# A change to a kernel

A Trainium2 kernel in raw Bass. Each change is traced through the code before it is run; then its result is given, and at the end why.

## The inputs

From the reference program:

~~~python
D_MODEL = 1024
BATCH = 1
SEQ = 512
DEPTH = 2
N_MIXERS = 2
N_A_LAYERS = (DEPTH + 1) // 2
N_B_LAYERS = DEPTH // 2
DIL_CONFIGS = ((128, 1), (512, 4), (2048, 16))
N_GROUPS = len(DIL_CONFIGS)
A_HEADS = 8
A_HEAD_DIM = 128
A_WIDTH = A_HEADS * A_HEAD_DIM
A_QKV_COLS = 3 * N_GROUPS * A_WIDTH
B_HEADS = 8
Q_LORA = 256
KV_LORA = 128
NOPE_DIM = 128
ROPE_DIM = 64
V_DIM = 128
QK_DIM = NOPE_DIM + ROPE_DIM
B_IN_COLS = Q_LORA + KV_LORA + ROPE_DIM
D_FF = 4 * D_MODEL
ROPE_THETA = 10000.0
EPS = 1e-6
Q_BLOCK = 128
NEG_FILL = -1e30
DEPTH_2 = 1
D_MIX = D_MODEL
D_ATTN = D_MIX // 2
D_LRU = D_MIX - D_ATTN
HEAD_DIM = 64
V_DIM_2 = 2 * HEAD_DIM
N_ATTN_HEADS = D_ATTN // V_DIM_2
N_LRU_BLOCKS = 8
LRU_BLOCK = D_LRU // N_LRU_BLOCKS
CONV_WIDTH = 4
CONV_PAD = (CONV_WIDTH // 2, CONV_WIDTH - 1 - CONV_WIDTH // 2)
LRU_C = 8.0
MIX_IN = 3 * D_ATTN + 2 * D_LRU
D_FF_2 = ((8 * D_MODEL // 3 + 127) // 128) * 128
N_SUB = 3
_first_inputs = second_inputs
def setup_inputs(seed=0):
    out = dict(first_inputs(seed))
    for name, value in second_inputs(seed + 1).items():
        if name != "x":
            out[name + "_2"] = value
    return out
def setup_inputs(seed=0):
    import zlib
    import numpy as np
    out = dict(_drawn_inputs(seed))
    spreads = {}
    factors = {'norm_mix': 3.663,
     'a_q_gain': 8.0,
     'a_k_gain': 8.0,
     'b_q_a_gain': 8.0,
     'b_kv_a_gain': 4.324,
     'b_q_gain': 8.0,
     'b_k_gain': 8.0,
     'b_ada_2': 4.08,
     'norm_g_2': 4.033,
     'lru_lambda_2': 25.167,
     'conv_w_2': 5.209,
     'conv_b_2': 8.0,
     'lru_w_gate_2': 5.924,
     'lru_b_gate_2': 8.0}
    for name, (base, spread) in spreads.items():
        noise = np.random.default_rng([zlib.crc32(name.encode()), seed]).standard_normal(out[name].shape)
        drawn = base * np.exp(spread * noise) if base else spread * noise
        out[name] = __import__('jax').numpy.asarray(drawn.astype(out[name].dtype))
    for name, factor in factors.items():
        out[name] = (out[name] * factor).astype(out[name].dtype)
    return out
~~~

## The kernel

This version passes the check below. Parts that the changes do not touch are left out, as marked.

~~~python
from contextlib import ExitStack
import numpy as np
import concourse.bass as bass
from concourse import mybir
F32 = mybir.dt.float32
F32R = mybir.dt.float32r
I32 = mybir.dt.int32
ALU = mybir.AluOpType
ACT = mybir.ActivationFunctionType
AX = mybir.AxisListType
P = 128
T = 512
RES = 4
D = 1024
KT = D // P
UNIT = KT * P
EPS = 1e-6
HEADS = 8
# ... lines 19 to 29 left out
A_UNITS = HEADS * 9
U_A = 0
U_AO = U_A + A_UNITS
# ... lines 33 to 40 left out
U_MI = U_S1 + 2 * 3 * HALF
U_MO = U_MI + 20
# ... lines 43 to 54 left out
def slot(u):
    if u < R2:
        return u % 3
    if u < R3:
        return (u - R2) % 4
    return ((R3 - R2) % 4 + (u - R3) % 3) % 4
# ... lines 61 to 76 left out
def build(nc, stream, x_in, cols_in, crow_in, lam_in, pos_in, ada_in, gate_in, rope_in, consts_in, mask_in, out, stop="all"):
    with ExitStack() as ctx:
# ... lines 79 to 98 left out
        w_hi = fixed("w_hi", [P, 4, UNIT], F32R)
        w_lo = fixed("w_lo", [P, 4, UNIT], F32R)
# ... lines 101 to 111 left out
        a_oh = at("a_oh", [P, HEADS, T], arena, F32R)
        a_ol = at("a_ol", [P, HEADS, T], arena + 16 * KB, F32R)
        a_qk = at("a_qk", [P, 2, 5, T], arena + 32 * KB)
        a_mask = at("a_mask", [P, RES, T], arena + 52 * KB)
        a_pt = at("a_pt", [P, RES, T], arena + 60 * KB)
        a_cos = at("a_cos", [P, T], arena + 68 * KB)
        a_sin = at("a_sin", [P, T], arena + 70 * KB)
        a_raw = at("a_raw", [P, 2, T], arena + 72 * KB)
# ... lines 120 to 187 left out
        def bank(b, n=512, o=0):
            return psum[:, b, o:o + n]
        S = {}
# ... lines 191 to 210 left out
        def after(name, idx):
            v = idx + 1 + CREDIT.get(name, 0)
            return S[name], (max(v, 0) if isinstance(v, int) else v)
# ... lines 214 to 221 left out
        def tile_of(t, sl, w):
            return t[:, sl, w * P:(w + 1) * P]
# ... lines 224 to 244 left out
        def sum_event(nn, last=True):
# ... lines 246 to 267 left out
        def _(sp):
            def load_unit(u, sl, use0):
                sp.wait_ge(*after("lo", u - 3))
# ... lines 271 to 294 left out
            def ffn_loads(layer):
                sp.wait_ge(*after(("A_oL", "B_oL")[layer], HEADS - 1))
# ... lines 297 to 323 left out
        def _(pe):
            credits(pe, "mm", "A_T", "A_PV")
            def mm3(o, whi, wlo, xh, xl, start, stop, read=pairs):
                xh, xl = read(xh), read(xl)
                nc.tensor.matmul(o, whi, xh, start=start, stop=False)
                nc.tensor.matmul(o, whi, xl, start=False, stop=False)
                return nc.tensor.matmul(o, wlo, xh, start=False, stop=stop)
            def unit(u, sl, o, xh, xl, ready=None):
                pe.wait_ge(*after("lo", u))
                for k in range(KT):
                    if ready:
                        pe.wait_ge(*ready(k))
                    last = mm3(o, tile_of(w_hi, sl, k), tile_of(w_lo, sl, k), xh[:, k, :], xl[:, k, :], k == 0, k == KT - 1)
                last.then_inc(S["mm"], 1)
            def unit_pair(u, slots, outs, xh, xl, ready, turn=range(KT)):
                pe.wait_ge(*after("lo", u + 1))
                for k in turn:
                    pe.wait_ge(*ready(k))
                    for sl, o in zip(slots, outs):
                        last = mm3(o, tile_of(w_hi, sl, k), tile_of(w_lo, sl, k), xh[:, k, :], xl[:, k, :], k == turn[0], k == turn[-1])
                        if k == turn[-1]:
                            last.then_inc(S["mm"], 1)
# ... lines 346 to 352 left out
            def collected_first(kind, nn):
                pe.wait_ge(*collected(kind, nn, 6))
                nc.tensor.matmul(bank(7), ones[:], nrm[:, 0, :], start=True, stop=False).then_inc(S[kind + "_ms"], 1)
            def collected_last(kind, nn):
                pe.wait_ge(*after(kind + "_sq", 8 * nn + 7))
                nc.tensor.matmul(bank(7), ones[:], sq[:, 1, :], start=False, stop=True).then_inc(S[kind + "_ms"], 1)
# ... lines 359 to 371 left out
            def transposes(src, o, n):
                for b in range(n):
                    last = nc.tensor.transpose(o[:, b * P:(b + 1) * P], src[:, b * P:(b + 1) * P], ident[:])
                return last
            def a_post(h, j, par):
                if j == 0:
                    pe.wait_ge(*after("A_V", 3 * h - 1))
                elif j <= 6:
                    pe.wait_ge(*after("A_ln", 6 * h + j - 1))
                else:
                    pe.wait_ge(*after("A_V", 3 * h + j - 7))
                if j < 6:
                    pe.wait_ge(*after("A_sl", 6 * h + j))
                    c = slice((j % 2) * T, (j % 2 + 1) * T)
                    nc.tensor.matmul(bank(7), ones_r[:], pairs(w_hi[:, 3, c]), start=True, stop=False)
                    nc.tensor.matmul(bank(7), ones_r[:], pairs(w_lo[:, 3, c]), start=False, stop=True).then_inc(S["A_ms"], 1)
                else:
                    pe.wait_ge(*after("A_evac", 9 * h + j))
                    transposes(a_vc if j == 6 else a_raw[:, (par + j) % 2, :], bank(7), RES).then_inc(S["A_vt"], 1)
            def a_scores(g, r0, par):
                q = a_qk[:, par, :, :]
                if r0 == 0:
                    pe.wait_ge(*after("A_rope", 6 * g + 5))
                pe.wait_ge(*after("A_mx", 4 * g + r0 - 1))
                for r in (r0, r0 + 1):
                    for t in range(4):
                        nc.tensor.matmul(psum[32 * t:32 * t + 32, 2 + r % 2, 0:256], q[:, 0, r * P + 32 * t:r * P + 32 * t + 32],
                                         a_k0[:, par, t * P:t * P + 256], start=True, stop=True)
                for r in (r0, r0 + 1):
                    b = 2 + r % 2
                    c = slice(r * P, (r + 1) * P)
                    nc.tensor.matmul(bank(b, P, 256), q[:, 1, c], q[:, 3, c], start=True, stop=True)
                    nc.tensor.matmul(bank(b, P, 384), q[:, 2, c], q[:, 4, c], start=True, stop=True).then_inc(S["A_S"], 1)
            def a_transposes(g, r):
                m = 4 * g + r
                pe.wait_ge(*after("A_p", 2 * m + 1))
                pe.wait_ge(*after("A_pt", m - 2))
                transposes(a_s[:, r % 2, :], bank(4 + r % 2), 4).then_inc(S["A_T"], 1)
            def a_values(g, r):
                m = 4 * g + r
                pe.wait_ge(*after("A_pt", m))
                if r == 0:
                    pe.wait_ge(*after("A_V", 3 * g + 2))
                    pe.wait_ge(*after("A_oL", g - 1))
                for b in (1, 2):
                    last = nc.tensor.matmul(bank(6, P, r * P), a_v[:, b, r * P:(r + 1) * P], a_pt[:, r, (b + 1) * P:(b + 2) * P],
                                            start=(r == 0 and b == 1), stop=(r == 3 and b == 2), skip_group_check=True)
                if r == 3:
                    out = bank(6).rearrange("p (r i) -> p r i", r=RES)
                    for t in range(4):
                        for c in range(2):
                            u = (t + c) % 4
                            last = nc.tensor.matmul(out[:, :, 32 * t:32 * t + 32], a_v[:, 0, u * P:(u + 1) * P],
                                                    a_pt[:, :, c * P + 32 * t:c * P + 32 * t + 32],
                                                    start=False, stop=(c == 1), skip_group_check=True)
                last.then_inc(S["A_PV"], 1)
            def a_head(h, par, project=True, attend=True):
                for j in range(9):
                    n = 9 * h + j
                    if project:
                        pe.wait_ge(*after("A_evac", n - 2))
                        unit(U_A + n, j % 3, bank((par + j) % 2), h_hi, h_lo)
                        if j >= 1:
                            a_post(h, j - 1, par)
                    if attend:
                        if j == 0:
                            a_post(h - 1, 8, 1 - par)
                        if j in (0, 2):
                            a_scores(h - 1, j, 1 - par)
                        if j in (2, 4):
                            a_transposes(h - 1, j - 2)
                            a_transposes(h - 1, j - 1)
# ... lines 444 to 452 stand in the diff
                if kind == "Y":
                    collected_sums(kind, nn)
            def ffn(layer, i, first=False, last=False):
                u0 = (U_F0, U_F1)[layer]
                c = 4 * layer + i
                for j in range(16):
                    if first and j in (0, 2):
                        pe.wait_ge(*after("R_x", 8 * layer + 5 + j))
                    if j < 4:
                        pe.wait_ge(*after("F_x", 8 * c + j - 4))
# ... lines 463 to 466 left out
                    sl = slot(u0 + j)
                    if j == 1:
                        unit_pair(u0 + 16 * i, (slot(u0), sl), (bank(0), bank(1)), *FFN_IN[layer], norm_ready(1 + 2 * layer))
                        if first:
                            collected_sums("N", 1 + 2 * layer)
                    elif 2 <= j < 8:
                        unit(u0 + 16 * i + j, sl, bank(j % 4), *FFN_IN[layer])
                    elif j == 9:
                        unit_pair(u0 + 16 * i + 8, (slot(u0 + 8), sl), (bank(0), bank(1)), f_hi, f_lo,
                                  lambda k: after("F_lo", 8 * c + k))
                    elif j >= 10:
                        unit(u0 + 16 * i + j, sl, bank(j % 4), f_hi, f_lo)
                if last and layer == 1:
                    collected_sums("N", 4)
                    idle_before(4)
            def swiglu(ph, half):
                u0 = (U_S1, U_S2)[ph] + 33 * half
                c = 2 * ph + half
                for n in range(30):
# ... lines 486 to 493 left out
                    if n < 2:
                        if n == 1:
                            unit_pair(u0, (slot(u0), slot(u0 + 1)), (bank(0), bank(1)), h_hi, h_lo, norm_ready((4, 6)[ph]))
                        continue
                    if n < 22:
                        unit(u0 + n, slot(u0 + n), o, h_hi, h_lo)
                        continue
                    d = n - 22
                    for k in range(HALF):
                        w = HALF * d + k
                        u = u0 + 22 + w // KT
                        if w % KT == 0:
                            pe.wait_ge(*after("lo", u))
                        if d == 0:
                            pe.wait_ge(*after("Sw_lo", HALF * c + k))
                        m = mm3(o, tile_of(w_hi, slot(u), w % KT), tile_of(w_lo, slot(u), w % KT),
                                s_hi[:, k, :], s_lo[:, k, :], k == 0, k == HALF - 1)
                        if w % KT == KT - 1:
                            m.then_inc(S["mm"], 1)
# ... lines 513 to 518 left out
            def first_sum(j, free):
                pe.wait_ge(*free)
                pe.wait_ge(*after("A_sl", j))
                c = slice((j % 2) * T, (j % 2 + 1) * T)
                nc.tensor.matmul(bank(7), ones_r[:], pairs(w_hi[:, 3, c]), start=True, stop=False)
                nc.tensor.matmul(bank(7), ones_r[:], pairs(w_lo[:, 3, c]), start=False, stop=True).then_inc(S["A_ms"], 1)
            def first_value(p, src, free=None):
                if free is not None:
                    pe.wait_ge(*free)
                pe.wait_ge(*after("A_evac", p))
                transposes(src, bank(6), RES).then_inc(S["A_vt"], 1)
            unit(0, 0, bank(0), a_oh, a_ol, lambda k: after("E_lo", k))
            unit(1, 1, bank(1), a_oh, a_ol)
            pe.wait_ge(S["par_in"], 32)
            collected_sums("N", 0)
            unit(2, 2, bank(2), a_oh, a_ol)
            pe.wait_ge(*after("pre_v", 0))
            nc.tensor.matmul(bank(5, 2), ones[0:64, :], small[0:64, 12:14], start=True, stop=True).then_inc(S["pre_p"], 1)
            unit_pair(3, (0, 1), (bank(3), bank(4)), h_hi, h_lo, norm_ready(0))
            first_sum(0, after("N_ln", 0))
            pe.wait_ge(*after("pre_a", 0))
            unit(5, 2, bank(5), h_hi, h_lo)
            pe.wait_ge(S["tab_in"], 16 * 4)
            first_value(0, a_vc)
            first_sum(1, after("A_ln", 0))
            pe.wait_ge(*after("A_evac", 0))
            unit(6, 0, bank(0), h_hi, h_lo)
            first_sum(2, after("A_ln", 1))
            pe.wait_ge(*after("A_evac", 1))
            unit(7, 1, bank(1), h_hi, h_lo)
            first_sum(3, after("A_ln", 2))
            first_sum(4, after("A_ln", 3))
# ... lines 551 to 565 stand in the diff
            ffn(0, FFN_CHUNKS - 1, last=True)
            def b_bank_free(e):
                if e < 20:
                    pe.wait_ge(*(after("BI_ev", e) if e < 4 else b_evacuated(e - 4)))
                elif e < 24:
                    pe.wait_ge(*after("B_qs", e - 20))
                else:
                    pe.wait_ge(*after("B_ql", e - 24))
            def b_key_tile(e):
                b_bank_free(e)
                sl = slot(U_BK)
                return mm3(bank(e % 4), tile_of(w_hi, sl, e), tile_of(w_lo, sl, e), b_lh[:, 0, :], b_ll[:, 0, :], True, True, read=lambda t: t)
            def b_value_tile(e):
# ... lines 579 to 581 left out
                whi, wlo = (w[:, slot(U_BV), half * 512:(half + 1) * 512] for w in (w_hi, w_lo))
# ... lines 583 to 586 left out
            def b_query_tile(e):
                b_bank_free(e)
                for k in range(2):
                    u, w = divmod(2 * (e - 16) + k, KT)
                    sl = slot(U_BQ + u)
                    last = mm3(bank(e % 4), tile_of(w_hi, sl, w), tile_of(w_lo, sl, w), b_lh[:, 1 + k, :], b_ll[:, 1 + k, :],
                               k == 0, k == 1)
                return last
# ... lines 595 to 604 left out
            def b_query_sums(g):
# ... lines 606 to 610 left out
                for t in range(4):
                    last = nc.tensor.matmul(o[32 * t:32 * t + 32, :], ones[:, 0:32], b_sqn[:, t, :], start=False, stop=True,
                                            skip_group_check=True)
                last.then_inc(S["Q_ms"], 1)
# ... lines 615 to 628 left out
            pe.wait_ge(*after("lo", U_BK))
# ... lines 630 to 638 left out
            pe.wait_ge(*after("lo", U_BV))
# ... lines 640 to 644 left out
            for e in range(16, 28):
                if e % 4 == 0:
                    pe.wait_ge(*after("lo", U_BQ + (e - 16) // 4))
# ... lines 648 to 675 left out
            def b_values(m):
# ... lines 677 to 683 left out
                for b in range(RES):
                    last = nc.tensor.matmul(bank(4 + h % 2, P, r * P), b_v[:, b, h * P:(h + 1) * P],
                                            b_pt[:, m % 2, b * P:(b + 1) * P], start=(b == 0), stop=(b == 3))
                last.then_inc(S["B_PV"], 1)
# ... lines 688 to 748 left out
            def c_scores(m):
# ... lines 750 to 752 left out
                for s in range(2):
                    half = slice(64 * s, 64 * s + 64)
                    last = nc.tensor.matmul(bank(2 + s), m_qk[half, hd % 2, 0, r * P:(r + 1) * P], m_qk[half, hd % 2, 1, :],
                                            start=True, stop=True)
                last.then_inc(S["C_S"], 1)
# ... lines 758 to 762 left out
            def c_values(m):
# ... lines 764 to 769 left out
                for b in range(RES):
                    last = nc.tensor.matmul(bank(5 + 2 * (hd % 2), P, r * P), m_v[:, hd % 2, b * P:(b + 1) * P],
                                            m_wt[:, b * P:(b + 1) * P], start=(b == 0), stop=(b == 3))
                last.then_inc(S["C_PV"], 1)
# ... lines 774 to 781 left out
            for n in range(2, 20):
                u = U_MI + n
                pe.wait_ge(*after("M_ev", n - 2))
                pe.wait_ge(*after("lo", u))
                for k in range(KT):
# ... lines 787 to 803 left out
                    last = mm3(bank(n % 2), tile_of(w_hi, slot(u), k), tile_of(w_lo, slot(u), k), h_hi[:, k, :], h_lo[:, k, :],
                               k == 0, k == KT - 1)
                last.then_inc(S["mm"], 1)
# ... lines 807 to 827 left out
        def _(act):
            A = nc.scalar.activation
            def split(u, u0=None, more=0):
                u0 = u if u0 is None else u0
                if u0 >= UNITS:
                    return
                act.wait_ge(S[f"raw{slot(u0)}"], 16 * (slot_use(u0) + more + 1))
                act.wait_ge(*after("mm", slot_before(u) if isinstance(u, int) else u - 3))
                A(w_hi[:, slot(u0), :], raw[:, slot(u0), :], ACT.Copy).then_inc(S["hi"], 1)
            def squares(nn, k, src, ready):
                act.wait_ge(*ready)
# ... lines 839 to 841 left out
            def collected_squares(kind, nn, k, src, ready):
                act.wait_ge(*ready)
                if k >= 2:
                    act.wait_ge(*collected(kind, nn, max(k - 2, 1)))
# ... lines 846 to 849 left out
                A(sq[:, k % 2, :], src, ACT.Square).then_inc(S[kind + "_sq"], 1)
# ... lines 851 to 854 left out
            def inverse_root(src, dst, width, ln, lnv, rs, power=-0.5, parted=False):
                to, by = (stored(dst), by_parity(src)) if parted else (dst, src)
                A(to, by, ACT.Ln, bias=col("eps"), scale=1.0 / width).then_inc(S[ln], 1)
                act.wait_ge(*after(ln, lnv))
                A(dst, dst, ACT.Exp, scale=power).then_inc(S[rs], 1)
            def norm(nn, free, shift=None):
                act.wait_ge(*after("N_ms", sum_event(nn)))
                inverse_root(bank(7), rst[:, 0, :], D, "N_ln", nn, "N_rst", parted=True)
                if free is not None:
                    act.wait_ge(*after("mm", free))
                for k in range(KT):
                    act.wait_ge(*scaled(nn, k))
                    if shift is None:
                        A(h_hi[:, k, :], nrm[:, k % 2, :], ACT.Copy).then_inc(S["N_hi"], 1)
                    else:
                        A(h_hi[:, k, :], nrm[:, k % 2, :], ACT.Identity, bias=shift(k)).then_inc(S["N_hi"], 1)
            def gained_high(k, gain, to=h_hi):
                A(stored(to[:, k, :]), by_parity(x[:, k, :]), ACT.Copy, scale=gain).then_inc(S["N_hi"], 1)
            def a_head(h, par, project=True, attend=True, h0=0):
                more = (h - h0) * 3
                for j in range(9):
                    n = 9 * h + j
                    if project:
                        split(U_A + n + 2, U_A + 9 * h0 + j + 2, more)
                        act.wait_ge(*after("mm", U_A + n))
                        if j < 2:
                            act.wait_ge(*after("A_vt", 3 * h - 2 + j))
                        elif j == 6:
                            act.wait_ge(*after("A_vt", 3 * h - 3))
                        else:
                            act.wait_ge(*after("A_qn", 6 * h + min(j - 2, 5)))
                        if j == 6:
                            v = bank((par + j) % 2).rearrange("p (r i) -> p r i", r=RES)
                            A(a_vc[:, 64:T].rearrange("p (i r) -> p r i", r=RES), v[:, :, 0:112], ACT.Copy)
                            A(a_vc[:, 0:64].rearrange("p (i r) -> p r i", r=RES), v[:, :, 112:128], ACT.Copy).then_inc(S["A_evac"], 1)
                        else:
                            if j < 6:
                                q = 6 * h + j
                                act.wait_ge(*after("A_ms", q - 2))
                                A(stored(sq[:, j % 2, :]), by_parity(bank((par + j) % 2)), ACT.Square).then_inc(S["A_sq"], 1)
                            A(a_raw[:, (par + j) % 2, :], bank((par + j) % 2), ACT.Copy).then_inc(S["A_evac"], 1)
                        if j < 6:
                            act.wait_ge(*after("A_sq", q))
                            A(w_hi[:, 3, (j % 2) * T:(j % 2 + 1) * T], sq[:, j % 2, :], ACT.Copy).then_inc(S["A_sh"], 1)
                        if 1 <= j < 7:
                            q = 6 * h + j - 1
                            act.wait_ge(*after("A_ms", q))
                            act.wait_ge(*after("A_qn", q - 2))
                            inverse_root(bank(7), rst[:, (j - 1) % 2, :], P, "A_ln", q, "A_rst")
                    if attend:
                        g = h - 1
                        for s in range(2):
                            if j in (0, 2):
                                act.wait_ge(*after("A_mx", 4 * g + j + s))
                                A(a_s[:, s, :], a_s[:, s, :], ACT.Exp, bias=small[:, s:1 + s], scale=-1.0,
                                  accum_out=small[:, 4 + s:5 + s]).then_inc(S["A_exp"], 1)
                            if j in (2, 4):
                                m = 4 * g + j - 2 + s
                                act.wait_ge(*after("A_T", m))
                                act.wait_ge(*after("A_PV", 4 * g - 1))
                                A(a_pt[:, j - 2 + s, :], bank(4 + s), ACT.Copy).then_inc(S["A_pt"], 1)
                        if j == 7:
                            act.wait_ge(*after("A_PV", 4 * g + 3))
                            A(a_oh[:, bass.ds(g, 1), :].rearrange("p a (c n) -> p (a c) n", c=2), by_parity(bank(6)), ACT.Copy).then_inc(S["A_oH"], 1)
            def outward(u0, rx, nn):
                for o in range(KT):
                    split(u0 + o + 2)
                    if o >= 1:
                        collected_squares("N", nn, o - 1, x[:, o - 1, :], after(rx[0], rx[1] + o - 1))
                        gained_high(o - 1, col("norm_ffn", 4 * (nn - 1) + o - 1), FFN_IN[nn // 2][0])
                collected_squares("N", nn, 7, x[:, 7, :], after(rx[0], rx[1] + 7))
                gained_high(7, col("norm_ffn", 4 * (nn - 1) + 7), FFN_IN[nn // 2][0])
# ... lines 927 to 929 left out
            def ffn(layer, i, first=False, last=False):
                u0 = (U_F0, U_F1)[layer]
                c = 4 * layer + i
                for j in range(16):
# ... lines 934 to 942 left out
                    if j < 8:
                        act.wait_ge(*after("mm", u))
                        act.wait_ge(*after("F_s", 8 * c + j - 2))
                        A(stored(f_r[:, j % 2, :]), by_parity(bank(j % 4)), ACT.Relu).then_inc(S["F_r"], 1)
                    if 1 <= j < 9:
                        act.wait_ge(*after("F_s", 8 * c + j - 1))
                        if j == 1:
                            act.wait_ge(*after("mm", u0 + 16 * i - 1))
                        A(f_hi[:, j - 1, :], f_s[:, (j - 1) % 2, :], ACT.Copy).then_inc(S["F_hi"], 1)
# ... lines 952 to 955 left out
                if last:
                    collected_squares("N", 2 + 2 * layer, 7, x[:, 7, :], after("F_x", 8 * c + 7))
                    if layer == 0:
                        gained_high(7, col("norm_mix", 15))
            def swiglu(ph, half):
                u0 = (U_S1, U_S2)[ph] + 33 * half
                c = 2 * ph + half
                act.preload_act_table_set("silu_and_others")
                for j in range(33):
                    split(u0 + j + 2)
                    if j < 22 and j % 2 == 0:
                        q = HALF * c + j // 2
                        act.wait_ge(*after("mm", u0 + j))
                        act.wait_ge(*after("Sw_s", q - 2))
                        A(stored(s_g[:, q % 2, :]), by_parity(bank(j % 6)), ACT.Silu).then_inc(S["Sw_g"], 1)
                    if 2 <= j <= 22 and j % 2 == 0:
                        q = HALF * c + j // 2 - 1
                        act.wait_ge(*after("Sw_s", q))
                        if j == 2 and c > 0:
                            act.wait_ge(*after("mm", u0 - 1))
                        A(s_hi[:, j // 2 - 1, :], s_s[:, q % 2, :], ACT.Copy).then_inc(S["Sw_hi"], 1)
                    if half == 1 and j == 22:
                        act.preload_act_table_set("natural_log_exp_and_others")
# ... lines 979 to 987 left out
            def post_norm(yy, nn):
                act.wait_ge(*after("Y_ms", 2 * yy + 1))
                inverse_root(bank(7), rst[:, 1, :], D, "Y_ln", yy, "Y_rst")
                if nn is not None:
# ... lines 992 to 994 left out
            act.preload_act_table_set("natural_log_exp_and_others")
            act.wait_ge(S["col_in"], 16)
            def first_high(k):
                act.wait_ge(S[f"x_in{k // 4}"], 16)
                A(stored(a_oh[:, k, :]), by_parity(x[:, k, :]), ACT.Copy, scale=col("norm_mix", k)).then_inc(S["E_hi"], 1)
            def first_square(k):
                collected_squares("N", 0, k, x[:, k, :], (S[f"x_in{k // 4}"], 16))
            def first_split(j):
                act.wait_ge(*after("A_evac", j + 1))
                act.wait_ge(*after("A_ms", j - 2))
# ... lines 1005 to 1014 stand in the diff
                inverse_root(bank(7), rst[:, j % 2, :], P, "A_ln", j, "A_rst")
            for k in range(4):
                first_high(k)
            split(0)
            for k in range(2):
                first_square(k)
            for k in range(4, KT):
                first_high(k)
            split(1)
            for k in range(2, KT):
                first_square(k)
            split(2)
            split(3)
            act.wait_ge(*after("N_ms", sum_event(0)))
            inverse_root(bank(7), a_s[:, 0, :], D, "N_ln", 0, "N_rst")
            split(4)
            act.wait_ge(S["par_in"], 32)
            A(ones_r[:], ones[:], ACT.Copy)
            for k in range(KT):
                act.wait_ge(*scaled(0, k))
                A(h_hi[:, k, :], nrm[:, k % 2, :], ACT.Copy).then_inc(S["N_hi"], 1)
                if k == 3:
                    first_split(0)
            first_split(1)
            act.wait_ge(*after("pre_v", 0))
            act.wait_ge(*after("pre_p", 0))
            A(small[:, 14:16], bank(5, 2), ACT.Exp).then_inc(S["pre_a"], 1)
            split(5)
            first_root(0)
            for j in range(2, 6):
                first_evac(j, j + 1, (0, 0, 3, 4, 5, 0)[j], j - 2)
# ... lines 1046 to 1055 stand in the diff
            a_head(7, 1, h0=7)
            a_head(8, 0, project=False)
            outward(U_AO, ("R_x", 0), 1)
            split(U_F0 + 2)
            split(U_F0 + 3)
            condition(0)
            lam = COLS["lru_lambda"][0]
            A(small[:, 16:24], cols[:, lam:lam + 8], ACT.Abs).then_inc(S["pre_a"], 1)
            act.wait_ge(*after("pre_a", 1))
            A(small[:, 24:32], small[:, 16:24], ACT.Exp, scale=-1.0).then_inc(S["pre_a"], 1)
            ffn(0, 0, first=True)
# ... lines 1067 to 1070 left out
            ffn(0, FFN_CHUNKS - 1, last=True)
            def b_latent_square(n, src, s, free):
                act.wait_ge(*after("BI_ev", src))
                act.wait_ge(*free)
                A(sq[:, s, :], b_lat[:, src, :], ACT.Square).then_inc(S["BI_sq"], 1)
            def b_latent_high(t):
                act.wait_ge(*after("BI_s", t))
                A(b_lh[:, t, :], nrm[:, t % 2, :], ACT.Copy).then_inc(S["BI_hi"], 1)
            def b_evac(e):
# ... lines 1080 to 1085 left out
                A(dst, bank(e % 4), ACT.Copy).then_inc(S["B_ea"], 1)
            def b_query_rope(c):
                e = 16 + c
                act.wait_ge(*b_out(e))
                A(b_qr[:, c, :], bank(e % 4), ACT.Copy, scale=col("b_q_gain", 1)).then_inc(S["B_qg"], 1)
                A(b_sqr[:, c, :], bank(e % 4), ACT.Square).then_inc(S["B_qs"], 1)
            def b_query_nope(h):
                e = 20 + h
                act.wait_ge(*b_out(e))
                A(h_hi[:, h, :], bank(e % 4), ACT.Copy)
# ... lines 1096 to 1117 left out
            def b_key_high(h):
# ... lines 1119 to 1125 left out
                A(b_kh[:, par, :], nrm[:, 0, :], ACT.Copy).then_inc(S["P_hi"], 1)
                act.wait_ge(*after("P_s", 2 * h + 1))
                A(b_krh[:, par, :], nrm[:, 1, :], ACT.Copy).then_inc(S["P_hi"], 1)
                act.wait_ge(*after("B_rp", 1 + h // 2))
                A(b_qs[half, par, :], b_qr[half, h // 2, :], ACT.Copy).then_inc(S["P_qh"], 1)
# ... lines 1131 to 1137 left out
            A(b_kr[:], b_lat[:, 1, :], ACT.Copy, scale=col("b_k_gain", 1)).then_inc(S["B_kg"], 1)
# ... lines 1139 to 1182 left out
            def b_copy(m):
# ... lines 1184 to 1186 left out
                A(b_pt[:, m % 2, :], bank(2 + m % 2), ACT.Copy).then_inc(S["B_pt"], 1)
            def b_output(h):
                act.wait_ge(*after("B_PV", 4 * h + 3))
                A(stored(h_hi[:, h, :]), by_parity(bank(4 + h % 2)), ACT.Copy).then_inc(S["B_oH"], 1)
# ... lines 1191 to 1229 left out
            def m_evac(n):
                act.wait_ge(*after("mm", U_MI + n))
                if n < 4:
                    dst = m_xr[:, n, 2:2 + T].rearrange("p (i r) -> p r i", r=RES)
                    A(dst, bank(n % 2).rearrange("p (r i) -> p r i", r=RES), ACT.Copy).then_inc(S["M_ev"], 1)
                elif n < 16:
# ... lines 1236 to 1242 left out
                    A(m_tmp[:, n % 2, :], bank(n % 2), ACT.Copy, scale=-C_SCALE if (n - 4) % 3 == 0 else 1.0).then_inc(S["M_ev"], 1)
                else:
                    act.wait_ge(*after("M_h", n - 16))
                    A(m_gl[:, n - 16, :], bank(n % 2), ACT.Copy).then_inc(S["M_ev"], 1)
# ... lines 1247 to 1266 left out
            def m_value(h):
# ... lines 1268 to 1270 left out
                A(m_v[:, h % 2, :], bank(6), ACT.Copy).then_inc(S["M_V"], 1)
            def c_copy(m):
# ... lines 1273 to 1275 left out
                A(m_wt[:], bank(4), ACT.Copy).then_inc(S["C_pt"], 1)
# ... lines 1277 to 1292 left out
            def c_high(hd):
                act.wait_ge(*after("C_s", hd))
                A(o_hi[:, hd, :], nrm[:, 1, :], ACT.Copy).then_inc(S["C_hi"], 1)
# ... lines 1296 to 1304 left out
            def m_rec_high(t):
                act.wait_ge(*after("M_ge", 2 * t + 1))
                A(stored(r_hi[:, t, :]), by_parity(m_gl[:, t, :]), ACT.Copy, scale=0.5).then_inc(S["M_rh"], 1)
            for n in range(20):
                if n != 18:
                    split(U_MI + n + 2)
                if n == 2:
                    act.preload_act_table_set("sigmoid_and_others")
# ... lines 1313 to 1317 left out
                if n == 5:
                    m_sigmoids(3)
                    act.preload_act_table_set("natural_log_exp_and_others")
# ... lines 1321 to 1326 left out
                if n == 8:
                    act.preload_act_table_set("sqrt_and_others")
                    m_sqrts(0)
                    m_sqrts(1)
                    act.preload_act_table_set("natural_log_exp_and_others")
                for k in range(KT):
                    at_step = n * MIX + k
                    if at_step in SOFT_AT:
# ... lines 1335 to 1345 left out
                        if m == 15:
                            split(U_MI + n + 2)
                            act.preload_act_table_set("exp_and_others")
                        if m in (15, 16, 17):
                            m_gelu_tanh(m - 15)
                        if m == 17:
                            act.preload_act_table_set("natural_log_exp_and_others")
                            m_rec_high(0)
                            m_rec_high(1)
                    if at_step in VALUE_AT:
                        m_value(VALUE_AT.index(at_step))
                if n == 7:
                    for t in range(1, 4):
# ... lines 1359 to 1375 stand in the diff
            post_norm(1, 6)
            norm(6, U_MO - 1, lambda k: ada_col(2, 0, k))
            swiglu(1, 0)
            swiglu(1, 1)
            post_norm(2, None)
            for k in range(LAST_ON_PE):
                act.wait_ge(*after("Sw_out", 4 * (KT - 1) + k))
                A(x[:, k, :], last_bank(k), ACT.Copy).then_inc(S["Y_sq"], 1)
        @block.vector
        def _(dve):
            V = nc.vector
            credits(dve, "A_mx", "A_oL", "AD", "ADc", "F_x", "F_s", "F_lo", "B_oL")
            def norm(nn, gain, shift=None, src=None):
                def low(k):
                    dve.wait_ge(*after("N_hi", 8 * nn + k))
                    if shift is None:
# ... lines 1392 to 1404 left out
            def gained_low(nn, k, gain, to=FFN_IN[0]):
                dve.wait_ge(*after("N_hi", 8 * nn + k))
                V.scalar_tensor_tensor(out=stored(to[1][:, k, :]), in0=by_parity(x[:, k, :]), scalar=gain, in1=stored(f32(to[0][:, k, :])),
                                       op0=ALU.mult, op1=ALU.subtract).then_inc(S["N_lo"], 1)
            def collect(kind, nn, k):
                dve.wait_ge(*after(kind + "_sq", 8 * nn + k))
                if k >= 2:
                    dve.wait_ge(*collected(kind, nn, k - 1))
                V.tensor_tensor(nrm[:, 0, :], sq[:, 0, :] if k == 1 else nrm[:, 0, :], sq[:, k % 2, :], ALU.add).then_inc(S[kind + "_ac"], 1)
            def low(u, sl):
                dve.wait_ge(*after("hi", u))
                V.tensor_tensor(w_lo[:, sl, :], raw[:, sl, :], f32(w_hi[:, sl, :]), ALU.subtract).then_inc(S["lo"], 1)
# ... lines 1417 to 1426 left out
            def first_scaled(p, out, src, r):
                dve.wait_ge(*after("mm", U_A + p))
# ... lines 1429 to 1459 left out
            first_scaled(0, a_vc[:, 0:64].rearrange("p (i r) -> p r i", r=RES), v0[:, :, 112:128], rv[:, :, 112:128]).then_inc(S["A_evac"], 1)
            first_scaled(1, a_raw[:, 0, :], bank(1), r0).then_inc(S["A_evac"], 1)
# ... lines 1462 to 1464 left out
            first_scaled(2, a_raw[:, 1, :], bank(2), r0).then_inc(S["A_evac"], 1)
# ... lines 1466 to 1469 left out
            def a_rope(h, j, par):
# ... lines 1471 to 1474 left out
                V.scalar_tensor_tensor(out=t1, in0=a_raw[:, (par + j) % 2, :], scalar=gain, in1=rst[:, j % 2, :],
                                       op0=ALU.mult, op1=ALU.mult).then_inc(S["A_qn"], 1)
                dve.wait_ge(*after("A_qn", q))
# ... lines 1478 to 1488 left out
            def a_square_low(h, j):
                dve.wait_ge(*after("A_sh", 6 * h + j))
                c = slice((j % 2) * T, (j % 2 + 1) * T)
                V.tensor_tensor(w_lo[:, 3, c], sq[:, j % 2, :], f32(w_hi[:, 3, c]), ALU.subtract).then_inc(S["A_sl"], 1)
            def a_value(h, j):
# ... lines 1494 to 1496 left out
                V.tensor_copy(a_v[:, j - 6, :], bank(7)).then_inc(S["A_V"], 1)
            def a_head(h, par, project=True, attend=True):
                g = h - 1
                for j in range(9):
                    for s in range(2):
                        if attend and j in (1, 3):
                            m = 4 * g + j - 1 + s
                            dve.wait_ge(*after("A_exp", m))
                            V.reciprocal(rden[:, s:s + 1], den[:, s:s + 1]).then_inc(S["A_p"], 1)
                            dve.wait_ge(*after("A_p", 2 * m))
                            V.tensor_scalar(a_s[:, s, :], a_s[:, s, :], rden[:, s:s + 1], None, ALU.mult).then_inc(S["A_p"], 1)
                        if attend and j in (0, 2):
                            m = 4 * g + j + s
                            dve.wait_ge(*after("A_S", m))
                            dve.wait_ge(*after("A_T", m - 2))
                            V.memset(small[:, 62 + s:63 + s], 0.0)
                            V.tensor_tensor_reduce(out=a_s[:, s, :], in0=bank(2 + s), in1=a_mask[:, j + s, :], scale=-A_SCALE,
                                                   scalar=-NEG, op0=ALU.add, op1=ALU.min, accum_out=mx[:, s:s + 1]).then_inc(S["A_mx"], 1)
                    if project and j < 6:
                        a_square_low(h, j)
                    if project:
                        low(9 * h + j + 2, (j + 2) % 3)
                    if project and 1 <= j < 7:
                        a_rope(h, j - 1, par)
                    if project and 7 <= j:
                        a_value(h, j - 1)
                    if attend and j == 0:
                        a_value(h - 1, 8)
                    if attend and j == 7:
                        dve.wait_ge(*after("A_oH", g))
                        gg = bass.ds(g, 1)
                        V.tensor_tensor(a_ol[:, gg, :].rearrange("p a (c n) -> p (a c) n", c=2), by_parity(bank(6)),
                                        f32(a_oh[:, gg, :]).rearrange("p a (c n) -> p (a c) n", c=2), ALU.subtract).then_inc(S["A_oL"], 1)
            def first_token_values(i, j):
                dve.wait_ge(*after("A_vt", i))
                V.tensor_copy(a_v[:, j, :], bank(6)).then_inc(S["A_V"], 1)
            a_square_low(0, 0)
            a_square_low(0, 1)
            low(5, 2)
            dve.wait_ge(S["tab_in"], 16 * 4)
            a_rope(0, 0, 0)
            first_token_values(0, 0)
            for j in range(2, 6):
                a_square_low(0, j)
# ... lines 1541 to 1548 stand in the diff
                a_head(2 * i + 2, 0)
            a_head(7, 1)
            a_head(8, 0, project=False)
            def outward(u0, nn):
                for o in range(KT):
                    low(u0 + o + 2, slot(u0 + o + 2))
                    if o >= 2:
                        collect("N", nn, o - 1)
                    if o >= 1:
                        gained_low(nn, o - 1, col("norm_ffn", 4 * (nn - 1) + o - 1), FFN_IN[nn // 2])
                    dve.wait_ge(*after("mm", u0 + o))
                    V.tensor_tensor(x[:, o, :], x[:, o, :], bank(o % 4), ALU.add).then_inc(S["R_x"], 1)
                gained_low(nn, 7, col("norm_ffn", 4 * (nn - 1) + 7), FFN_IN[nn // 2])
# ... lines 1562 to 1569 left out
            def ffn(layer, i, first=False, last=False):
                u0 = (U_F0, U_F1)[layer]
                c = 4 * layer + i
                for j in range(16):
                    u = u0 + 16 * i + j
                    if not (first and j < 2):
                        low(u + 2, slot(u + 2) if last else slot(u0 + j + 2))
# ... lines 1577 to 1593 left out
                    if last and j >= 10:
                        collect("N", 2 + 2 * layer, j - 9)
                    if last and j >= 9 and layer == 0:
                        gained_low(2, j - 9, col("norm_mix", 8 + j - 9))
                    if j >= 8:
                        dve.wait_ge(*after("mm", u))
# ... lines 1600 to 1638 left out
            def b_latent(o):
                dve.wait_ge(*after("mm", U_BIN + o))
# ... lines 1641 to 1824 left out
            def swiglu(ph, half):
                c = 2 * ph + half
                u0 = (U_S1, U_S2)[ph] + 33 * half
# ... lines 1828 to 1830 left out
                ready = u0 + 2
# ... lines 1832 to 1836 left out
                for jj in range(HALF):
# ... lines 1838 to 1844 left out
                    dve.wait_ge(*after("mm", u0 + 2 * jj + 1))
# ... lines 1846 to 2027 left out
            for o in range(KT):
# ... lines 2029 to 2031 left out
                dve.wait_ge(*after("mm", U_MO + o))
# ... lines 2033 to 2167 left out
~~~

## The check

Each version is built for the chip and then run in the instruction-level simulator with its race detector on. The run must end, and the outputs must be finite and agree with the reference within bounds. A version can fail by a data race, a semaphore race, a deadlock, NaN or inf, wrong values, a read of memory that it has not written, or a refusal by the build. The simulator fills memory that was never written with NaN and refuses most reads of bytes that still belong to an earlier tile.

## Change 1, to the kernel above

~~~diff
--- before.py
+++ after.py
@@ -444,9 +444,10 @@
                         if j in (4, 6):
                             a_values(h - 1, j - 4)
                             a_values(h - 1, j - 3)
-            def outward(u0, xh, xl, ready, free, kind, nn, b0=0, turn=range(KT)):
-                pe.wait_ge(*free(1))
-                unit_pair(u0, (slot(u0), slot(u0 + 1)), (bank(b0), bank(b0 + 1)), xh, xl, ready, turn)
+            def outward(u0, xh, xl, ready, free, kind, nn, b0=0, begun=False, turn=range(KT)):
+                if not begun:
+                    pe.wait_ge(*free(1))
+                    unit_pair(u0, (slot(u0), slot(u0 + 1)), (bank(b0), bank(b0 + 1)), xh, xl, ready, turn)
                 for o in range(2, KT):
                     pe.wait_ge(*free(o))
                     unit(u0 + o, slot(u0 + o), bank((o + b0) % 4), xh, xl)
@@ -551,15 +552,41 @@
             pe.wait_ge(*after("A_evac", 6))
             unit(8, 2, bank(0), h_hi, h_lo)
             first_sum(5, after("A_ln", 4))
-            first_value(7, a_raw[:, 1, :], after("A_V", 0))
+            first_value(7, a_pt[:, 0, :], after("A_V", 0))
             pe.wait_ge(*after("A_pad", 0))
             pe.wait_ge(*after("A_ln", 5))
             with pe.Fori(0, 3) as i:
                 a_head(2 * i + 1, 1)
                 a_head(2 * i + 2, 0)
             a_head(7, 1)
-            a_head(8, 0, project=False)
-            outward(U_AO, a_oh, a_ol, lambda k: after("A_oL", k), lambda o: after("R_x", o - 4), "N", 1)
+            def a_out(o, *ks):
+                for k in ks:
+                    pe.wait_ge(*after("A_oL", k))
+                    last = mm3(bank(o), tile_of(w_hi, slot(U_AO + o), k), tile_of(w_lo, slot(U_AO + o), k), a_oh[:, k, :], a_ol[:, k, :],
+                               k == 0, k == KT - 1)
+                    if k == KT - 1:
+                        last.then_inc(S["mm"], 1)
+            a_scores(7, 0, 1)
+            a_post(7, 8, 1)
+            pe.wait_ge(*after("lo", U_AO))
+            a_out(0, 0, 1)
+            a_scores(7, 2, 1)
+            a_transposes(7, 0)
+            a_transposes(7, 1)
+            a_out(0, 2, 3, 4, 5)
+            a_transposes(7, 2)
+            a_transposes(7, 3)
+            a_values(7, 0)
+            a_values(7, 1)
+            pe.wait_ge(*after("lo", U_AO + 1))
+            a_out(1, 0, 1)
+            a_values(7, 2)
+            a_values(7, 3)
+            a_out(0, 6)
+            a_out(1, 2, 3, 4, 5, 6)
+            a_out(0, 7)
+            a_out(1, 7)
+            outward(U_AO, a_oh, a_ol, None, lambda o: after("R_x", o - 4), "N", 1, begun=True)
             ffn(0, 0, first=True)
             with pe.Fori(1, FFN_CHUNKS - 1) as i:
                 ffn(0, i)
@@ -1005,10 +1032,11 @@
                 A(stored(sq[:, j % 2, :]), by_parity(a_raw[:, j % 2, :]), ACT.Square).then_inc(S["A_sq"], 1)
                 act.wait_ge(*after("A_sq", j))
                 A(w_hi[:, 3, (j % 2) * T:(j % 2 + 1) * T], sq[:, j % 2, :], ACT.Copy).then_inc(S["A_sh"], 1)
-            def first_evac(j, p, b, free):
+            def first_evac(j, p, b, free, to=None):
                 act.wait_ge(*after("mm", U_A + p))
-                act.wait_ge(*after("A_qn", free))
-                A(a_raw[:, j % 2, :], bank(b), ACT.Copy).then_inc(S["A_evac"], 1)
+                if free is not None:
+                    act.wait_ge(*after("A_qn", free))
+                A(a_raw[:, j % 2, :] if to is None else to, bank(b), ACT.Copy).then_inc(S["A_evac"], 1)
             def first_root(j):
                 act.wait_ge(*after("A_ms", j))
                 act.wait_ge(*after("A_qn", j - 2))
@@ -1046,10 +1074,10 @@
                 first_split(j)
                 split(j + 4)
                 first_root(j - 1)
+            first_evac(7, 7, 1, None, a_pt[:, 0, :])
             split(10)
             first_root(5)
-            first_evac(7, 7, 1, 5)
-            first_evac(8, 8, 0, 5)
+            first_evac(8, 8, 0, 4)
             with act.Fori(0, 3) as i:
                 a_head(2 * i + 1, 1, h0=1)
                 a_head(2 * i + 2, 0, h0=2)
@@ -1359,17 +1387,20 @@
                         m_decay(1, t)
                 if n == 19:
                     c_norm(3)
+                    act.preload_act_table_set("exp_and_others")
                     m_rec_high(2)
                 m_evac(n)
                 if n >= 16:
                     m_gelu_square(n - 16)
             c_high(3)
-            act.preload_act_table_set("exp_and_others")
             m_gelu_tanh(3)
+            split(U_MO + 2)
             m_rec_high(3)
-            act.preload_act_table_set("natural_log_exp_and_others")
             for o in range(KT):
-                split(U_MO + o + 2)
+                if o >= 1:
+                    split(U_MO + o + 2)
+                if o == 1:
+                    act.preload_act_table_set("natural_log_exp_and_others")
                 if o >= 1:
                     y_squares(1, o - 1, after("MO_y", o - 1))
             y_squares(1, 7, after("MO_y", 7))
@@ -1541,8 +1572,8 @@
                 low(j + 4, (j + 4) % 3)
                 a_rope(0, j - 1, 0)
             low(10, 1)
+            first_token_values(1, 1)
             a_rope(0, 5, 0)
-            first_token_values(1, 1)
             dve.wait_ge(S["msk_in"], 16)
             with dve.Fori(0, 3) as i:
                 a_head(2 * i + 1, 1)
~~~

### Trace

1. Hunks in order.
- PE `outward` gains `begun`, which skips `free(1)` and the first `unit_pair`.
- PE `first_value(7, ...)` reads `a_pt[:, 0, :]`, not `a_raw[:, 1, :]`. `a_head(8, 0, project=False)` is unrolled and interleaved with `a_out` on banks 0 and 1.
- ACT `first_evac` gains `to` and an optional `free`.
- ACT evacuation 7 moves ahead of `split(10)`, goes to `a_pt[:, 0, :]` and waits on no `A_qn`. Evacuation 8 waits `A_qn` 4 instead of 5.
- ACT tail: the table preloads and `split(U_MO + 2)` move.
- DVE: `first_token_values(1, 1)` precedes `a_rope(0, 5, 0)`.

2. `outward` body. After the guarded pair come `free(o)` and `unit(...)` for o = 2 to 7, then, for kind "Y" only, the sums. `ready=None` is used only by the skipped pair. The dropped `free(1)` is `R_x` index -3, a wait for 0. Other callers stand in left-out lines, so how they pass `turn` is not visible.

3. Are banks 0 and 1 free when `a_out` starts? Head 7 has par 1: n = 70 goes to bank (1+7)%2 = 0 and n = 71 to bank 1. PE waits `A_evac` 70 in `a_post(7, 7, 1)` and `A_evac` 71 in `a_post(7, 8, 1)`, both ahead of `a_out(0, 0, 1)`. Both banks are free.

4. `a_out` operands. DVE makes `lo` 72 and 73 at j = 7 and 8 of head 7, in slots (7+2)%3 = 0 and (8+2)%3 = 1. `slot(72)` = 0 and `slot(73)` = 1, if `U_AO` lies below `R2`. Each k waits `A_oL` k. DVE issues that after waiting `A_oH`, so `a_oh` and `a_ol` are both covered. k runs 0 to 7 once per bank: `start` at 0, `stop` at 7. `mm` rises first for unit 72, then for 73, as the old pair did. The matmuls between use other banks (2 to 6), and a `first_mm` clears only its own bank, so the open groups survive.

5. Can the unrolled order deadlock? Scores 28 and 29 precede the bank 7 transpose. DVE takes `A_S` 28 and 29, then `a_value(7, 8)`, so that order agrees. `a_scores(7, 2)` waits `A_mx` 29, already available. DVE then needs `A_S` 30 and 31 and `A_T` 28 and 29, issued before transposes 2 and 3. Values wait `A_pt`, `A_V` 23 and `A_oL` 6, all produced earlier. `a_out(0, 7)` follows `A_PV` 31. No cycle appears. Banks 2 and 3 are reused by `outward` after `A_p` 63, which follows the last DVE read of those banks.

6. `a_pt[:, 0, :]` as destination. ACT writes it before `A_evac` 7, and PE reads it after waiting for that. The next write is ACT's `A_pt` for m = 0, after `A_T` 0. PE's transposes complete in program order (the Trainium skill's TensorE page), so that read is finished. Whether left-out prelude lines use those bytes is not visible.

7. Evacuation 7 reads bank 1 after `mm` 7. PE issues unit 7 after `A_evac` 1 and before `first_sum(3, A_ln 2)`; ACT has already made `A_ln` 2. DVE's wait for `A_vt` 1 needs unit 8, `A_sl` 5, `A_ln` 4 and `A_evac` 7, none of which needs `a_rope(0, 5)`. No deadlock here either.

8. Evacuation 8 writes `a_raw[:, 0, :]`. Its last DVE reader is `a_rope(0, 4, 0)`, signalled by `A_qn` 4. `a_rope(0, 5, 0)` reads slot 5%2 = 1. For this buffer alone, 4 is enough.

9. The removed `A_qn` 5 waits guarded another write: who next writes `a_raw[:, 1, :]`? It is ACT in `a_head(1, 1)` at j = 0, since (par + j)%2 = 1: `A(a_raw[:, (par + j) % 2, :], bank(...), ACT.Copy)`. The DVE reader before it is `in0=a_raw[:, (par + j) % 2, :]` in `a_rope(0, 5, 0)`, completion `A_qn` 5.

10. Does any wait before that copy imply `A_qn` 5?
- `split(11)`: raw data and `mm` 8. Neither needs rope 5.
- `after("mm", 9)`: PE unit 9 waits `lo` 9 (DVE, before rope 4), `A_evac` 7, `A_ln` 5 (ACT) and `A_pad` 0.
- `A_vt` 3*1-2+0 = 1: the transposes of `a_pt[:, 0, :]`, fed by evacuation 7, which has no `A_qn` wait now.
- `A_ms` 6-2 = 4: a PE sum, earlier.
- Earlier on ACT: `first_root(5)` waits `A_qn` 3 and evacuation 8 waits `A_qn` 4.

DVE now runs `first_token_values(1, 1)` and only then rope 5, so even `A_V` 1 would say nothing about it. The first PE wait that covers rope 5 is `A_rope` 5 in `a_scores(0, ...)`, issued after unit 9's increment.

11. Could `A_pad` 0 close it? Its increment is in left-out lines. It is waited on once before the loop, while `A_rope` guards the roped operands in `a_scores`. The printed DVE lines between rope 4 and the loop contain no pad increment; only one hidden inside `a_rope` could help. `act.Fori` is a loop on one engine, and no printed line makes it a barrier.

12. Before the change, ACT itself waited `A_qn` 5 in both `first_evac` calls, which ordered this write. Later heads keep it through `min(j - 2, 5)` at j = 7 and 8. Only the first head loses it. Unit 9's matmuls probably make the copy late enough in time, but that is no ordering.

13. ACT tail. `exp_and_others` now also covers copies and squares, which the skill's ScalarE page calls filler in every set, and that page has tanh in this set too. `split(U_MO + 2)` waits for a unit no later than `U_MO - 1`, whose `mm` `m_evac(19)` has already met. `natural_log_exp_and_others` returns at o = 1, before the later `post_norm`.

14. Weighing: the attention tail, banks, `mm` order and tables hold on the printed lines. The fault met first would be ACT's write of `a_raw[:, 1, :]` for unit 9 against DVE's read in `a_rope(0, 5, 0)`, with no semaphore chain between them. A data race report is the forecast, with residual doubt resting on the unseen `A_pad` increment.

Verdict before the run: it fails with a data race (chance of passing: 14 in 100).

### Result

The version failed with a data race.

~~~text
RaceCondition: Single-core race (core 0)
WRITE(a_raw_73) without proper synchronization with prior op READ(a_raw_73) which is DVE instruction #82, but this WRITE is only synchronized with DVE instructions through #75.
Prior Instruction I-14699 : DVE TensorScalarPtr wait:S[A_rst]>=6 out=[dt.float32@nrm_60_set:[[1024, 128], [1, 512]]] in=[dt.float32@a_raw_73_set+512:[[1024, 128], [1, 512]], dt.float32@cols_49_set+37:[[215, 128], [1, 1]], dt.float32@rst_61_set+512:[[1024, 128], [1, 512]]] op0=AluOpType.mult reverse0=False op1=AluOpType.mult reverse1=False apply_transpose=False is_tensor_scalar_addr=False is_scalar_tensor_tensor=True is_tensor_tensor_scan=False negate_second_output=False  update:S[A_qn]++1
Current Instruction I-11313 : ACT Activation out=[dt.float32@a_raw_73_set+512:[[1024, 128], [1, 512]]] in=[dt.float32@psum_set+512:[[4096, 128], [1, 512]], 0, 1, 0] func=ActivationFunctionType.Copy  update:S[A_evac]++1
~~~

## Trying a fix

Step 10 of the trace found it: the ACT write at `a_raw_73_set+512`, copied from bank 1, is unit 9's evacuation; DVE #82, waiting `A_rst`>=6, is `a_rope(0, 5, 0)`. DVE order reaches only #75. ACT needs `A_qn` 5 before the loop; evacuation 8 can keep 4.

~~~diff
--- before.py
+++ after.py
@@ -1079,4 +1079,5 @@
             first_root(5)
             first_evac(8, 8, 0, 4)
+            act.wait_ge(*after("A_qn", 5))
             with act.Fori(0, 3) as i:
                 a_head(2 * i + 1, 1, h0=1)
~~~

The wait puts the DVE read before every copy of head 1 on ACT. It should not deadlock: rope 5 needs `first_root(5)` and, through `A_vt` 1, evacuation 7, both issued by ACT earlier, and PE's path to `A_vt` 1 needs neither evacuation 8 nor head 1. No count changes. What remains is a hidden second fault, such as left-out uses of `a_pt` bytes or the unrolled attention tail, whose printed waits hold. Chance of passing: 85 in 100.

The patched version passed the check.

The pass confirms that ACT's wait for `A_qn` 5 orders the reported write; the patched version was not run on a chip. It cures the fault and keeps evacuation 8 at index 4, but `split(11)`, which touches no `a_raw`, now waits as well. Index 5 on evacuation 8 would also order the write, holding that copy too. The hunks passed together; none is proven alone.

## Why change 1 failed

A buffer slot may be overwritten only after its last reader has finished, on whichever engine that reader runs. The rule comes from the code and the message. Before the change, the two index 5 waits in the prologue protected head 1's first copy into `a_raw[:, 1, :]`; the change removed one and lowered the other to 4. The skill pages say that engines synchronize only through semaphores, so a chip has the same hazard; whether timing would expose it was not run.

The trace in hindsight. The forecast was right; steps 9 and 10 decided it by naming the pair that the message reports.

Step 13 goes too far in one attribution: the ScalarE page names relu, copy, identity and abs as the filler in every set, not square, so that page does not support the claim for squares.

The failing run settles step 11's doubt: no hidden `A_pad` increment ordered the write. Step 11 goes too far where it says that only an increment inside `a_rope` could help: one in left-out lines of another engine, issued after a wait for `A_qn` 5, would have ordered it too. Step 11 rested on left-out lines, as did `U_AO` below `R2` in step 4 and earlier uses of `a_pt` in step 6. The patched version passed with the unrolled attention tail, the `a_pt` evacuation and the moved table preloads, so the check found no fault in what steps 2 to 7 and 13 cover.

To carry over. When a wait is removed or its index lowered because its own destination does not need it, list every later access by that engine, or by an engine ordered behind it through a semaphore, that relied on the old index, including the first loop trip's writes to ring slots.
